# A change to a kernel

A Trainium2 kernel in raw Bass. Each change is traced through the code before it is run; then its result is given, and at the end why.

## The inputs

From the reference program:

~~~python
D_MODEL = 1024
BATCH = 1
SEQ = 512
DEPTH = 1
DEC_BATCH = 1
DEC_SEQ = 32
PAST_LEN = 128
CHUNK = 64
QBLOCK = 128
H_D = 4
DK_D = 64
DV_D = 128
H_R = 4
DK_R = 128
DV_R = 128
MIX_WIDTH = H_D * DV_D + H_R * DV_R
IN_COLS = 2 * H_D * 2 * DK_D + H_D * DV_D + 2 * H_R * DK_R + 2 * H_R * DV_R
N_MEM = 256
H_X = 4
HD_X = D_MODEL // H_X
PEER_HEADS = 8
N_KEYS = 128
N_EXPERTS = N_KEYS * N_KEYS
PEER_TOPK = 16
D_KEY = 256
PEER_BLOCK = 256
EPS = 1e-6
kernel_name = 'hybrid_diffattn_retnet_peer_stream_step'
_drawn_inputs = setup_inputs
def setup_inputs(seed: int = 0) -> dict:
    key = jax.random.key(seed)
    ks = jax.random.split(key, 32)
    nrm = lambda k, shape, s: jax.random.normal(k, shape, jnp.float32) * s
    gain = lambda k, shape: 1.0 + 0.01 * jax.random.normal(k, shape, jnp.float32)
    return {
        'x_prompt': nrm(ks[0], (BATCH, SEQ, D_MODEL), 1.0),
        'x_sample': nrm(ks[1], (DEC_BATCH, DEC_SEQ, D_MODEL), 1.0),
        'mem_prompt': nrm(ks[2], (BATCH, N_MEM, D_MODEL), 1.0),
        'cache_da_k': nrm(ks[3], (DEPTH, DEC_BATCH, PAST_LEN, H_D, 2, DK_D), 1.0),
        'cache_da_v': nrm(ks[4], (DEPTH, DEC_BATCH, PAST_LEN, H_D, DV_D), 1.0),
        'state_ret': nrm(ks[5], (DEPTH, DEC_BATCH, H_R, DK_R, DV_R), 1.0),
        'cache_mem_k': nrm(ks[6], (DEPTH, DEC_BATCH, N_MEM, H_X, HD_X), 1.0),
        'cache_mem_v': nrm(ks[7], (DEPTH, DEC_BATCH, N_MEM, H_X, HD_X), 1.0),
        'g_mix': gain(ks[8], (DEPTH, D_MODEL)),
        'w_in': nrm(ks[9], (DEPTH, D_MODEL, IN_COLS), D_MODEL ** -0.5),
        'lam_q1': nrm(ks[10], (DEPTH, DK_D), 0.1),
        'lam_k1': nrm(ks[11], (DEPTH, DK_D), 0.1),
        'lam_q2': nrm(ks[12], (DEPTH, DK_D), 0.1),
        'lam_k2': nrm(ks[13], (DEPTH, DK_D), 0.1),
        'g_da': gain(ks[14], (DEPTH, H_D, DV_D)),
        'g_ret': gain(ks[15], (DEPTH, H_R, DV_R)),
        'w_out': nrm(ks[16], (DEPTH, MIX_WIDTH, D_MODEL), MIX_WIDTH ** -0.5),
        'g_cross': gain(ks[17], (DEPTH, D_MODEL)),
        'g_mem': gain(ks[18], (DEPTH, D_MODEL)),
        'w_xq': nrm(ks[19], (DEPTH, D_MODEL, D_MODEL), D_MODEL ** -0.5),
        'w_xk': nrm(ks[20], (DEPTH, D_MODEL, D_MODEL), D_MODEL ** -0.5),
        'w_xv': nrm(ks[21], (DEPTH, D_MODEL, D_MODEL), D_MODEL ** -0.5),
        'w_xo': nrm(ks[22], (DEPTH, D_MODEL, D_MODEL), D_MODEL ** -0.5),
        'g_ffn': gain(ks[23], (DEPTH, D_MODEL)),
        'w_pq': nrm(ks[24], (DEPTH, D_MODEL, PEER_HEADS * D_KEY), D_MODEL ** -0.5),
        'peer_k1': nrm(ks[25], (DEPTH, PEER_HEADS, N_KEYS, D_KEY // 2), (D_KEY // 2) ** -0.5),
        'peer_k2': nrm(ks[26], (DEPTH, PEER_HEADS, N_KEYS, D_KEY // 2), (D_KEY // 2) ** -0.5),
        'peer_u': nrm(ks[27], (DEPTH, N_EXPERTS, D_MODEL), D_MODEL ** -0.5),
        'peer_v': nrm(ks[28], (DEPTH, N_EXPERTS, D_MODEL), PEER_HEADS ** -0.5),
        'g_final': gain(ks[29], (D_MODEL,)),
    }
def setup_inputs(seed=0):
    import zlib
    import numpy as np
    out = dict(_drawn_inputs(seed))
    spreads = {}
    factors = {'g_mix': 2.877,
     'lam_q1': 5.719,
     'g_da': 19.953,
     'g_ret': 5.601,
     'g_cross': 8.0,
     'g_mem': 5.785,
     'g_ffn': 29.264,
     'g_final': 34.167,
     'cache_da_k': 7.273,
     'cache_da_v': 8.0}
    for name, (base, spread) in spreads.items():
        noise = np.random.default_rng([zlib.crc32(name.encode()), seed]).standard_normal(out[name].shape)
        drawn = base * np.exp(spread * noise) if base else spread * noise
        out[name] = __import__('jax').numpy.asarray(drawn.astype(out[name].dtype))
    for name, factor in factors.items():
        out[name] = (out[name] * factor).astype(out[name].dtype)
    return out
~~~

## The kernel

This version passes the check below. Parts that the changes do not touch are left out, as marked.

~~~python
from contextlib import ExitStack
import numpy as np
import concourse.bass as bass
from concourse import mybir
ALU = mybir.AluOpType
ACT = mybir.ActivationFunctionType
AX_X = mybir.AxisListType.X
F32 = mybir.dt.float32
F32R = mybir.dt.float32r
BF16 = mybir.dt.bfloat16
U32 = mybir.dt.uint32
P = 128
D = 1024
C = D // P
TP, TS = 512, 32
T = TP + TS
HT = T // 2
TILES = [(0, 128), (128, 128), (256, 128), (384, 128), (512, 32)]
NT = len(TILES)
HEADS = 4
DK = 64
PAST = 128
CHUNK = 64
MEM = 256
# ... lines 25 to 32 left out
NPAR = 8
QD, KD, VD, QR, KR, VR, GR = range(7)
# ... lines 35 to 37 left out
SLOTS = 7
# ... lines 39 to 41 left out
def block_number(i, b):
    return i * 7 + {QD: 0, KD: 1, VD: 2, KR: 3, QR: 4, VR: 5, GR: 6}[b]
HALF_SLOT = {QD: 0, KD: 1, VD: 0, KR: 1, QR: 0, VR: 0, GR: 1}
# ... lines 45 to 49 left out
S_MV1, S_QD, S_KD, S_VD = range(4)
RAW_SLOT = {QD: S_QD, KD: S_KD, VD: S_VD, QR: S_QR, KR: S_KR, VR: S_VR, GR: S_GR}
# ... lines 52 to 56 left out
NG = TS
ND = 384
NTD = ND // P
# ... lines 60 to 79 left out
STEPS = P // KG
# ... lines 81 to 85 left out
class Plan:
    def __init__(self, nc, start):
        self.nc, self.end, self.start_of = nc, start, {}
    def place(self, name, shape, dt=F32):
        at = -(-self.end // 32) * 32
        self.start_of[name] = at
        self.end = at + (2 if dt == BF16 else 4) * int(np.prod(shape[1:]))
        return self.nc.alloc_sbuf_tensor_at(name, shape, dt, offset=at)
class Steps:
    def __init__(self, eng, sem):
        self.eng, self.sem, self.here = eng, sem, 0
# ... lines 97 to 99 left out
    def link(self, ins):
        ins.then_inc(self.sem, 1)
        self.here += 1
        self.eng.wait_ge(self.sem, self.here)
def encoder_step(nc, d):
    with ExitStack() as whole:
        def sem(name):
            return whole.enter_context(nc.semaphore(name))
        plan = Plan(nc, nc.sbuf_base)
        xT = plan.place("xT", [P, C, T])
        sq = plan.place("sq", [P, 2, T])
        sq_sum = plan.place("sq_sum", [P, T])
        rms = plan.place("rms", [P, T])
        ident = plan.place("ident", [P, P])
        ones = plan.place("ones", [P, P])
        eps = plan.place("eps", [P, 2])
        gains = plan.place("gains", [P, 5, C])
        par = plan.place("par", [P, HEADS, NPAR])
        iota = plan.place("iota", [P, P])
        table = plan.place("table", [P, 1])[:]
        lam_in = plan.place("lam_in", [P, 4, DK])
        lam = plan.place("lam", [P, 4])
        rcol = plan.place("rcol", [P, NT])
        wring = plan.place("wring", [P, SLOTS, C, P])
        bank = [whole.enter_context(nc.psum_tensor(f"bank{b}", [P, 512], F32)) for b in range(8)]
        x_landed = [sem(f"x_landed{p}") for p in range(4)]
        const_landed = sem("const_landed")
        w_landed = [sem(f"w_landed{s}") for s in range(SLOTS)]
# ... lines 128 to 133 stand in the diff
        in_done, in_taken = sem("in_done"), sem("in_taken")
# ... lines 135 to 146 left out
        wo_done, wo_taken = sem("wo_done"), sem("wo_taken")
        xo_done, xo_taken = sem("xo_done"), sem("xo_taken")
        mem_landed = sem("mem_landed")
        x_done, x_taken = sem("x_done"), sem("x_taken")
# ... lines 151 to 155 left out
            sem("xt_taken"), sem("xpv_ready"), sem("xpv_taken"))
# ... lines 157 to 163 stand in the diff
        sc_ready, sc_taken = sem("sc_ready"), sem("sc_taken")
        dif_ready, gexp_ready, head_ready = sem("dif_ready"), sem("gexp_ready"), sem("head_ready")
# ... lines 166 to 172 stand in the diff
        ag_landed = [sem("ag_landed0"), sem("ag_landed1")]
# ... lines 174 to 185 left out
        hs = [halves.place(n, [P, C, T], F32R) for n in ("h_hi", "h_lo")]
        us01 = [halves.place(n, [P, 2, C, P], F32R) for n in ("u_hi", "u_lo")]
        front = Plan(nc, halves.end)
        def fr(name, shape, dt=F32):
            return front.place(name, shape, dt)
        dist = fr("dist", [P, TP])
        dist_s = fr("dist_s", [P, PAST + TS])
        decay = fr("decay", [P, HEADS, P])
        cross_scale = fr("cross_scale", [P, HEADS, P])
        mixedT = fr("mixedT", [P, C, T])
        memT = fr("memT", [P, C, MEM])
        memn = fr("memn", [P, C, MEM])
        hp = fr("hp", [P, NPAR])
        qdT, kdT, qrT, krT, grT = (fr(n, [P, T]) for n in ("qdT", "kdT", "qrT", "krT", "grT"))
        vd, vr, kn = (fr(n, [P, NT, P]) for n in ("vd", "vr", "kn"))
        ck, cv, st_in = fr("ck", [P, PAST]), fr("cv", [P, P]), fr("st_in", [P, P])
        S = fr("S", [P, 2, 2, TP])
# ... lines 203 to 205 left out
        sqo = fr("sqo", [P, T])
        rmo = fr("rmo", [P, T])
# ... lines 208 to 217 left out
        vT = xqT[:, 0]
# ... lines 219 to 224 stand in the diff
        assert front.end <= ZEROS_AT
        zeros = Plan(nc, ZEROS_AT).place("zeros", [P, ZW])
        first = Plan(nc, halves.end)
        us23 = [first.place(n, [P, 2, C, P], F32R) for n in ("u_hi_2", "u_lo_2")]
        us = [[us01[k][:, q] for q in range(2)] + [us23[k][:, q] for q in range(2)] for k in range(2)]
# ... lines 230 to 263 left out
        ret.end = max(ret.end, late_at + 56 * 1024)
# ... lines 265 to 307 left out
        def half(h):
# ... lines 309 to 320 stand in the diff
        def made(i, u):
            return i * TURN + (U_FIRST + u + 1)
        def room(i, u):
# ... lines 324 to 329 stand in the diff
            eng.wait_ge(st_stored, 32 + 32 * HEADS)
# ... lines 331 to 333 left out
        def _(sp):
            for s in (*act_stored, kd_stored, mk_stored, mv_stored):
# ... lines 336 to 352 stand in the diff
            turn_weights(0, GR, S_GR)
# ... lines 354 to 359 left out
            def after(s, n):
# ... lines 361 to 367 stand in the diff
                sp.dma_start(d["vds_out"][h], vd[0:TS, 4]).then_inc(vd_stored, 16)
# ... lines 369 to 385 left out
            split(block_number(0, KD))
# ... lines 387 to 393 stand in the diff
                turn_weights(i + 1, KD, S_KD)
# ... lines 395 to 427 left out
                clear(i * 12 + 11)
# ... lines 429 to 435 stand in the diff
            split(block_number(last, KR))
            weights(2, d["w_out"][1])
            sp.wait_ge(in_done, made(last, U_MK0))
# ... lines 439 to 599 left out
        def _(pool):
            def low(n, slot, dst, hi):
                pool.wait_ge(hi_ready, n + 1)
# ... lines 603 to 613 stand in the diff
                    pool.tensor_tensor(to[1][:, c], mixedT[:, c], to[0][:, c].bitcast(F32),
                                       ALU.subtract).then_inc(mixed_low, 1)
# ... lines 616 to 632 stand in the diff
                    low_mixed(0, MIXED_EARLY, hs)
# ... lines 634 to 712 left out
            for n, c in enumerate(SQ_POOLED):
                pool.wait_ge(sq_ready, C * NORM_FINAL + c + 1)
                if n == 0:
                    pool.tensor_copy(sq_sum2[:], sq[:, 0, 0:TP]).then_inc(sq_pooled, 1)
                else:
                    pool.wait_ge(sq_pooled, n)
# ... lines 719 to 760 stand in the diff
                    for h in range(2):
                        m = product(outs[h][:, 0:HT], slot, c, h, c == 0, c == C - 1, of)
                        if c == C - 1:
                            m.then_inc(done, 1)
                    if free and c < C - 1:
                        m.then_inc(chunk_free, 1)
            def project(i, b, free, first=0):
                halves_ready(block_number(i, b))
                for h in range(2):
                    pe.wait_ge(in_taken, free + h)
                    for c in range(C):
                        m = product(bank[(first + h) % 2][:, 0:HT], HALF_SLOT[b], c, h, c == 0, c == C - 1)
                    m.then_inc(in_done, 1)
# ... lines 774 to 838 left out
            def sums(src, ready_sem, value, done):
                pe.wait_ge(ready_sem, value)
# ... lines 841 to 847 stand in the diff
                project(i, QR, room(i, U_QR), first=U_QR)
# ... lines 849 to 866 left out
# ... lines 867 to 872 stand in the diff
                    m = pe.transpose(out, krT[:, tile_cols(t)], ident[:])
                m.then_inc(in_done, 2)
# ... lines 875 to 912 left out
# ... lines 913 to 926 stand in the diff
# ... lines 927 to 951 left out
# ... lines 952 to 958 stand in the diff
                halves_ready(N_XQ + (turn * 2 + b))
# ... lines 960 to 1034 left out
            def unit(n, j, h, slot):
                pe.wait_ge(unit_taken, n * 2 + (h + 1))
                out = bank[(2 * j + h + 2) % 4][:, 0:HT]
                for c in range(C):
                    m = product(out, slot, c, h, c == 0, c == C - 1)
                m.then_inc(unit_done, 1)
            def two_heads(i, first, last):
                for j in range(2):
                    for s in range(2):
# ... lines 1044 to 1059 stand in the diff
                    pe.wait_ge(pk_landed[j], i * 16 + 16)
# ... lines 1061 to 1072 left out
            def first_products(g, j, pooled):
                pe.wait_ge(hi_ready, g * GROUP + (FRONT + NPQ + j + 1))
                if pooled:
                    pe.wait_ge(lo_ready, g * GROUP + (FRONT + NPQ + j + 1))
                else:
# ... lines 1078 to 1084 stand in the diff
            pe.wait_ge(sc_taken, 1 + PH)
# ... lines 1086 to 1149 left out
        def _(act):
            def squares(chunk, src, n, parity):
                act.wait_ge(sq_used, chunk + 1)
                act.activation(sq[:, parity, 0:n], src, ACT.Square).then_inc(sq_ready, 1)
# ... lines 1154 to 1168 stand in the diff
            LOADS = {QD: (32, 16), KD: (32, 16), VD: (32, 16), QR: (32, 16), KR: (32, 32),
                     VR: (16, 16), GR: (16, 16)}
# ... lines 1171 to 1180 stand in the diff
                for m in range(C):
                    if blocks[m] is not None:
                        act.wait_ge(done, 2 * (m + 1))
                        split_high(*blocks[m], m % 2)
                    act.wait_ge(taken, 2 * m + 4)
                    act.activation(to[0][:, m], xT[:, m], ACT.Copy, scale=gains[:, k, m:m + 1]).then_inc(xh_ready, 1)
                    squares(C * k + m, xT[:, m], T, m % 2)
            for s, n in ((in_taken, 2), (at_taken, 1), (ro_copied, 1), (drms_ready, 1), (xe_ready, 1),
# ... lines 1189 to 1207 stand in the diff
            def unit_T(n, dst, fn=ACT.Copy, scale=1.0, first=0):
# ... lines 1209 to 1216 stand in the diff
                    keys = (t + 1) * P if t < 4 else PAST + TS
# ... lines 1218 to 1273 left out
                act.wait_ge(in_done, made(i, U_KT + 1))
                act.wait_ge(par_ready, i + 1)
                act.activation(kn[:, 0:4].rearrange("p t n -> p (t n)"), bank[0][:], ACT.Copy,
# ... lines 1277 to 1282 stand in the diff
                act.activation(sqo[:], od[:], ACT.Square).then_inc(dsq_ready, 1)
# ... lines 1284 to 1315 left out
                else:
                    for h in range(2):
# ... lines 1318 to 1334 stand in the diff
            blocks = [((b + 1) % 4, 16 * (2 * HEADS + 1 + b // 4)) for b in range(2, C)]
# ... lines 1336 to 1402 left out
            def two_heads(i, first, last):
                for j in range(2):
                    for s in range(2):
# ... lines 1406 to 1412 left out
                        for h in range(2):
                            act.wait_ge(unit_done, i * 8 + (4 + 2 * b + h + 1))
                            act.activation(qpT[:, s, half(h)], bank[(2 * b + h + 2) % 4][:, 0:HT],
# ... lines 1416 to 1425 stand in the diff
                    if first and j == 0:
                        act.wait_ge(rcol_ready, 2)
# ... lines 1428 to 1514 left out
            act.activation(rms[:, TP:T], bank[1][:, 0:NG], ACT.Sqrt, scale=1.0 / D,
                           bias=eps[:, 0:1]).then_inc(rms_s_ready, 1)
# ... lines 1517 to 1550 stand in the diff
                                  ALU.subtract).then_inc(last_low, 1)
            for s, n in ((s_taken, 1), (pv_taken, 2), (mixed_ready, 2), (wo_taken, 2), (xo_taken, 2),
                         (xpv_taken, 2)):
                dve.sem_inc(s, n)
# ... lines 1555 to 1576 stand in the diff
                dve.sem_inc(par_ready, 1)
# ... lines 1578 to 1607 left out
                for t in range(NT):
                    biased(t)
                    if t >= 2:
# ... lines 1611 to 1617 stand in the diff
                dve.tensor_tensor(qs[:, TP:T], qrT[:, TP:T], cross_scale[:, i, 0:TS], ALU.mult)
# ... lines 1619 to 1667 left out
                dve.wait_ge(gate_ready, i + 1)
                dve.tensor_tensor(mixedT[:, HEADS + i], ro[:], grT[:], ALU.mult).then_inc(mixed_ready, 1)
# ... lines 1670 to 1680 stand in the diff
                        dve.wait_ge(done, 2 * b + h + 1)
                        x = xT[:, b, half(h)]
                        dve.tensor_tensor(x, bank[h][:, 0:HT], x, ALU.add).then_inc(taken, 1)
                    for c in ([b - 1] if b else []) + ([b] if b == C - 1 else []):
                        low_of_x(k, highs, c, to)
                        add_squares(C * k + c, T, c % 2)
# ... lines 1687 to 1693 stand in the diff
                dve.wait_ge(x_taken, turn * 4 + 2 * b + 2 + 2)
                dve.tensor_tensor(xqT[:, b], (qrT, krT)[b][:], rms[:], ALU.mult).then_inc(xq_ready, 1)
# ... lines 1696 to 1731 left out
# ... lines 1732 to 1738 stand in the diff
            dve.wait_ge(rcol_ready, 1)
            dve.reciprocal(rcol[:, 0:NT - 1], rcol[:, 0:NT - 1])
            dve.reciprocal(rcol[0:TS, NT - 1:NT], rcol[0:TS, NT - 1:NT]).then_inc(rcol_ready, 1)
# ... lines 1742 to 1756 left out
            def low(n, s):
                dve.wait_ge(hi_ready, n + (FRONT + NPQ + 1))
                dve.tensor_tensor(us[1][s], wring[:, s], us[0][s].bitcast(F32), ALU.subtract).then_inc(low_ready, 1)
# ... lines 1760 to 1838 left out
            for p in range(PH):
                step.restart()
                for n, cost in enumerate(top_head(p)):
                    if p >= 2:
                        work(cost)
                    if waiting is not None and (n == 3 * NT - 1 if waiting == 0 else lows >= GROUP * EXP_AFTER[waiting] + 2):
                        finished(waiting)
# ... lines 1846 to 1854 stand in the diff
                    dve.sem_inc(dif_ready, 1)
                    waiting, unit = unit, unit + 1
# ... lines 1857 to 1998 left out
    par = np.zeros((P, HEADS, NPAR))
# ... lines 2000 to 2004 left out
    par = par.astype(np.float32)
# ... lines 2006 to 2016 left out
    outs = {
        "y": (P, C, T), "kd_out": (HEADS, P, T), "vd_out": (HEADS, P, 4, P), "vds_out": (HEADS, TS, P),
        "st_out": (HEADS, 2, P, P), "mk_out": (HEADS, P, 2, MEM), "mv_out": (HEADS, P, 2, MEM),
    }
# ... lines 2021 to 2041 left out
~~~

## The check

Each version is built for the chip and then run in the instruction-level simulator with its race detector on. The run must end, and the outputs must be finite and agree with the reference within bounds. A version can fail by a data race, a semaphore race, a deadlock, NaN or inf, wrong values, a read of memory that it has not written, or a refusal by the build. The simulator fills memory that was never written with NaN and refuses most reads of bytes that still belong to an earlier tile.

## Change 1, to the kernel above

~~~diff
--- before.py
+++ after.py
@@ -128,6 +128,8 @@
         sq_ready, sq_used, rms_ready = sem("sq_ready"), sem("sq_used"), sem("rms_ready")
         sums_ready = sem("sums_ready")
         h_ready = sem("h_ready")
+        gains_landed, half_high, half_low = sem("gains_landed"), sem("half_high"), sem("half_low")
+        inverse_ready, col_ready, scaled = sem("inverse_ready"), sem("col_ready"), sem("scaled")
         vec, passed = sem("vec_steps"), sem("waits_passed")
         lam_ready = sem("lam_ready")
         out_stored = sem("out_stored")
@@ -157,7 +159,6 @@
         mk_stored, mv_stored = sem("mk_stored"), sem("mv_stored")
         unit_done, unit_taken = sem("unit_done"), sem("unit_taken")
         hi_ready, lo_ready = sem("hi_ready"), sem("lo_ready")
-        hc_ready, hhi_ready = sem("hc_ready"), sem("hhi_ready")
         xh_ready, xl_ready, hx_ready, rcol_ready = sem("xh_ready"), sem("xl_ready"), sem("hx_ready"), sem("rcol_ready")
         chunk_free = sem("chunk_free")
         pk_landed = [sem("pk_landed0"), sem("pk_landed1")]
@@ -166,7 +167,7 @@
         zero_ready, zero_landed = sem("zero_ready"), sem("zero_landed")
         scattered = [sem(f"scattered{t}") for t in range(NTD)]
         act_stored = [sem(f"act_stored{j}") for j in range(GROUP)]
-        gate_ready, odd_ready = sem("gate_ready"), sem("odd_ready")
+        gate_ready = sem("gate_ready")
         first_high, first_low = sem("first_high"), sem("first_low")
         mixed_high, mixed_low, last_low = sem("mixed_high"), sem("mixed_low"), sem("last_low")
         wf_ready, whi_ready = sem("wf_ready"), sem("whi_ready")
@@ -219,6 +220,9 @@
         over_mem = Plan(nc, front.start_of["memT"])
         h2 = [over_mem.place("h2_hi", [P, C, T], F32R)]
         assert over_mem.end <= front.start_of["kdT"]
+        over_mixed = Plan(nc, front.start_of["mixedT"])
+        first_vd = [over_mixed.place(n, [P, C, P], F32R) for n in ("vd_hi", "vd_lo")]
+        assert over_mixed.end <= front.start_of["memT"]
         over_S = Plan(nc, front.start_of["S"])
         h2.append(over_S.place("h2_lo", [P, C, T], F32R))
         assert over_S.end <= front.start_of["st"]
@@ -309,12 +313,14 @@
             return slice(h * HT, (h + 1) * HT)
         def tile_cols(t):
             return slice(TILES[t][0], TILES[t][0] + TILES[t][1])
-        CONSTS = [(ident, "ident"), (ones, "ones"), (eps, "eps"), (gains, "gains"), (par, "par"),
-                  (iota, "iota"), (lam_in, "lam"), (dist, "dist"), (decay, "decay"),
-                  (cross_scale, "cross_scale")]
+        CONSTS = [(ones, "ones"), (eps, "eps"), (ident, "ident"), (lam_in, "lam"), (par, "par"),
+                  (iota, "iota"), (dist, "dist"), (decay, "decay"), (cross_scale, "cross_scale")]
         NCONST = 16 * (len(CONSTS) + 1)
         NORM_MIX, NORM_MEM, NORM_CROSS, NORM_FFN, NORM_FINAL = range(5)
-        H_FINAL = 2 * C
+        H_FINAL = C
+        HALVES_MIX, HALVES_CROSS, HALVES_FFN, HALVES_FIRST = 0, C, 2 * C, 3 * C
+        SCALED_FIRST, SCALED_TURN = 2, 5
+        S_OF_QR, S_OF_KR, S_OF_GR, S_OF_QD, S_OF_KD = 1, 2, 3, 4, 5
         MIXED_EARLY = [c for c in range(C) if c % HEADS < HEADS - 1]
         MIXED_LAST = [HEADS - 1, 2 * HEADS - 1]
         CROSS_EARLY, CROSS_LAST = list(range(2 * (HEADS - 1))), [2 * HEADS - 2, 2 * HEADS - 1]
@@ -324,6 +330,8 @@
             return i * TURN + (U_FIRST + u + 1)
         def in_sbuf(i, u):
             return i * TURN + (U_FIRST + u + 3)
+        def scaled_of(i, b):
+            return i * SCALED_TURN + (SCALED_FIRST + b)
         def results_stored(eng):
             eng.wait_ge(kd_stored, 16 + 16 * HEADS)
             eng.wait_ge(vd_stored, 32 + 32 * HEADS)
@@ -336,17 +344,22 @@
                 sp.sem_inc(s, 16)
             for s in (vd_stored, st_stored):
                 sp.sem_inc(s, 32)
-            for q in range(4):
+            def load_x(q):
                 sp.dma_start(xT[:, 2 * q:2 * q + 2], d["x"][:, 2 * q:2 * q + 2]).then_inc(x_landed[q], 16)
-            for tile, name in CONSTS:
-                sp.dma_start(tile[:], d[name]).then_inc(const_landed, 16)
-            sp.dma_start(dist_s[0:TS, :], d["dist_s"]).then_inc(const_landed, 16)
             def weights(slot, src):
                 sp.dma_start(wring[:, slot], src).then_inc(w_landed[slot], 16)
             def turn_weights(h, b, slot):
                 weights(slot, d["w_in"][h, b])
-            for b, slot in ((QD, S_QD), (KD, S_KD), (VD, S_VD)):
-                turn_weights(0, b, slot)
+            sp.dma_start(gains[:], d["gains"]).then_inc(gains_landed, 16)
+            load_x(0)
+            turn_weights(0, QD, S_QD)
+            turn_weights(0, KD, S_KD)
+            for q in range(1, 4):
+                load_x(q)
+            for tile, name in CONSTS:
+                sp.dma_start(tile[:], d[name]).then_inc(const_landed, 16)
+            sp.dma_start(dist_s[0:TS, :], d["dist_s"]).then_inc(const_landed, 16)
+            turn_weights(0, VD, S_VD)
             sp.dma_start(memT[:], d["mem"]).then_inc(mem_landed, 16)
             turn_weights(0, QR, S_QR)
             turn_weights(0, VR, S_VR)
@@ -361,7 +374,7 @@
                 sp.wait_ge(s, n)
                 sp.sem_inc(passed, 1)
             def store_differential(h, keys, values):
-                after(in_taken, keys)
+                after(scaled, keys)
                 sp.dma_start(d["kd_out"][h], kdT[:]).then_inc(kd_stored, 16)
                 after(in_taken, values)
                 sp.dma_start(d["vd_out"][h], vd[:, 0:4]).then_inc(vd_stored, 16)
@@ -387,7 +400,7 @@
             turn_weights(0, KR, S_KR)
             split(block_number(0, VD))
             weights(S_MK1, d["w_x"][0, MK + 1])
-            store_differential(0, 2 + 4, 2 + 8)
+            store_differential(0, SCALED_FIRST, 2 + 8)
             sp.wait_ge(zero_ready, 1)
             with sp.Fori(0, HEADS - 1) as i:
                 split(block_number(i, KR))
@@ -429,7 +442,7 @@
                 store_states(i)
                 after(ro_ready, i + 1)
                 head_cache(i + 1)
-                store_differential(i + 1, in_sbuf(i, U_KD + 1), in_sbuf(i, U_VDT + 1))
+                store_differential(i + 1, scaled_of(i, S_OF_KD), in_sbuf(i, U_VDT + 1))
             last = HEADS - 1
             split(block_number(last, QR))
             weights(S_MV1, d["w_x"][last, MV + 1])
@@ -603,11 +616,13 @@
                 pool.tensor_tensor(dst, wring[:, slot], hi.bitcast(F32), ALU.subtract).then_inc(lo_ready, 1)
             def low_block(n, raw, slot):
                 low(n, raw, us[1][slot], us[0][slot])
-            def low_odd(before):
-                for c in range(1, C, 2):
-                    pool.wait_ge(hhi_ready, C * before + c + 1)
-                    pool.tensor_tensor(hs[1][:, c], mixedT[:, c], hs[0][:, c].bitcast(F32),
-                                       ALU.subtract).then_inc(odd_ready, 1)
+            def low_part(slot, dst, high, done, part):
+                pool.wait_ge(*high)
+                pool.tensor_tensor(us[1][dst][:, part], wring[:, slot, part], us[0][dst][:, part].bitcast(F32),
+                                   ALU.subtract).then_inc(done, 1)
+            def scale(tile, filled):
+                pool.wait_ge(in_taken, filled)
+                pool.tensor_tensor(tile[:], tile[:], rms[:], ALU.mult).then_inc(scaled, 1)
             def low_mixed(first, chunks, to):
                 for k, c in enumerate(chunks):
                     pool.wait_ge(mixed_high, first + k + 1)
@@ -616,17 +631,32 @@
             def of_head(i, b):
                 low_block(block_number(i, b), RAW_SLOT[b], HALF_SLOT[b])
             pool.memset(zeros[:], 0).then_inc(zero_ready, 1)
-            for b in (QD, KD, VD, KR, QR):
-                of_head(0, b)
-                if b == QD:
-                    low_odd(0)
+            for n, b in enumerate((QD, KD)):
+                low_part(RAW_SLOT[b], HALF_SLOT[b], (half_high, n + 1), half_low, slice(0, C // 2))
+                low_part(RAW_SLOT[b], HALF_SLOT[b], (hi_ready, n + 1), lo_ready, slice(C // 2, C))
+            low(block_number(0, VD), S_VD, first_vd[1][:], first_vd[0][:])
+            of_head(0, KR)
+            pool.wait_ge(inverse_ready, 1)
+            scale(qdT, 2 + 2)
+            scale(kdT, 2 + 4)
+            of_head(0, QR)
+            def retention(i):
+                of_head(i, VR)
+                scale(qrT, in_sbuf(i, U_QR + 1))
+                of_head(i, GR)
+                scale(krT, in_sbuf(i, U_KR + 1))
             with pool.Fori(0, HEADS - 1) as i:
-                of_head(i, VR)
-                of_head(i, GR)
-                for b in (QD, KD, VD, KR, QR):
-                    of_head(i + 1, b)
-            of_head(HEADS - 1, VR)
-            of_head(HEADS - 1, GR)
+                retention(i)
+                of_head(i + 1, QD)
+                of_head(i + 1, KD)
+                scale(grT, in_sbuf(i, U_GR + 1))
+                of_head(i + 1, VD)
+                scale(qdT, in_sbuf(i, U_QD + 1))
+                scale(kdT, in_sbuf(i, U_KD + 1))
+                of_head(i + 1, KR)
+                of_head(i + 1, QR)
+            retention(HEADS - 1)
+            scale(grT, in_sbuf(HEADS - 1, U_GR + 1))
             for b in range(C):
                 low_block(N_WO + b, (b + 1) % 4, b % 2)
                 if b == 1:
@@ -719,42 +749,32 @@
                     pool.tensor_tensor(sq_sum2[:], sq_sum2[:], sq[:, 0, 0:TP], ALU.add).then_inc(sq_pooled, 1)
         @block.tensor
         def _(pe):
-            def norm_sums(k, n):
+            def norm_sums(k, n, of=sq_sum, by_token=False):
                 pe.wait_ge(sq_used, C * (k + 1) + 2)
                 if k:
                     pe.wait_ge(rms_ready, k)
                 if n == T:
-                    pe.matmul(bank[6][:, 0:HT], ones[:], sq_sum[:, 0:HT], start=True, stop=True)
-                    m = pe.matmul(bank[7][:, 0:HT], ones[:], sq_sum[:, HT:T], start=True, stop=True)
+                    pe.matmul(bank[6][:, 0:HT], ones[:], of[:, 0:HT], start=True, stop=True)
+                    m = pe.matmul(bank[7][:, 0:HT], ones[:], of[:, HT:T], start=True, stop=True)
                 else:
-                    m = pe.matmul(bank[6][:, 0:n], ones[:], sq_sum[:, 0:n], start=True, stop=True)
-                if k != NORM_FFN:
-                    m.then_inc(sums_ready, 1)
+                    m = pe.matmul(bank[6][:, 0:n], ones[:], of[:, 0:n], start=True, stop=True)
+                if by_token:
+                    for t in range(NT):
+                        rows = TILES[t][1]
+                        m = pe.matmul(bank[7][0:rows, HT + t:HT + t + 1], of[:, tile_cols(t)],
+                                      ones[:, 0:1], start=True, stop=True)
+                m.then_inc(sums_ready, 1)
             pe.sem_inc(unit_done, 4)
-            pe.wait_ge(const_landed, NCONST)
-            norm_sums(NORM_MIX, T)
             def passes(out, whi, wlo, xhi, xlo, first, last):
                 pe.matmul(out, whi, xhi, start=first, stop=False)
                 pe.matmul(out, whi, xlo, start=False, stop=False)
                 return pe.matmul(out, wlo, xhi, start=False, stop=last)
-            def chunk_normed(k, before, c):
-                if c % 2:
-                    pe.wait_ge(odd_ready, C // 2 * before + (c + 1) // 2)
-                else:
-                    pe.wait_ge(h_ready, C * k + c + 2)
             def halves_ready(n):
                 pe.wait_ge(hi_ready, n + 1)
                 pe.wait_ge(lo_ready, n + 1)
             def product(out, slot, c, h, first, last, of=hs):
                 return passes(out, us[0][slot][:, c], us[1][slot][:, c], of[0][:, c, half(h)],
                               of[1][:, c, half(h)], first, last)
-            def as_normed(outs, slot, k, before, done):
-                for c in range(C):
-                    chunk_normed(k, before, c)
-                    for h in range(2):
-                        m = product(outs[h][:, 0:HT], slot, c, h, c == 0, c == C - 1)
-                        if c == C - 1:
-                            m.then_inc(done, 1)
             def as_split(outs, slot, before, done, of, free=False):
                 for c in range(C):
                     pe.wait_ge(xl_ready, before + c + 1)
@@ -841,7 +861,7 @@
                 pe.matmul(bank[6][:, 0:HT], ones[:], src[:, 0:HT], start=True, stop=True)
                 pe.matmul(bank[7][:, 0:HT], ones[:], src[:, HT:T], start=True, stop=True).then_inc(done, 1)
             def mixer_turn(i, last):
-                pe.wait_ge(in_taken, in_sbuf(i, -5))
+                pe.wait_ge(scaled, scaled_of(i, 0))
                 pe.wait_ge(ro_copied, i + 1)
                 scores(i, 0)
                 memory_keys(i, U_MK0, S_MK0)
@@ -867,6 +887,7 @@
                 memory_values(i, 1, S_MV1, i * 32 + 32)
                 turn(i, 4)
                 pe.wait_ge(in_taken, room(i, U_KT + 1))
+                pe.wait_ge(scaled, scaled_of(i, S_OF_KR))
                 for t in range(NT):
                     rows = TILES[t][1]
                     out = bank[0][:, t * P:(t + 1) * P] if t < 4 else bank[1][0:rows, 0:P]
@@ -913,14 +934,37 @@
                 sums(sqo, dsq_ready, i * 2 + 2, dss_ready)
                 if not last:
                     turn_values(in_sbuf(i, U_VD + 1), room(i, U_VDT + 1))
-            halves_ready(block_number(0, QD))
-            pe.wait_ge(in_taken, 2)
-            as_normed(bank[0:2], HALF_SLOT[QD], NORM_MIX, 0, in_done)
-            project(0, KD, 3)
-            norm_sums(NORM_MEM, MEM)
-            project(0, VD, 5)
+            def begin_chunk(n, c):
+                if c == 0:
+                    pe.wait_ge(half_high, n + 1)
+                    pe.wait_ge(half_low, n + 1)
+                elif c == C // 2:
+                    halves_ready(n)
+                pe.wait_ge(xl_ready, HALVES_MIX + c + 1)
+                for h in range(2):
+                    m = product(bank[2 * n + h][:, 0:HT], n, c, h, c == 0, c == C - 1)
+                    if c == C - 1:
+                        m.then_inc(in_done, 1)
+            begin_chunk(0, 0)
+            begin_chunk(0, 1)
+            begin_chunk(1, 0)
+            begin_chunk(1, 1)
+            for c in range(2, C):
+                if c == C - 1:
+                    pe.wait_ge(const_landed, NCONST)
+                    norm_sums(NORM_MIX, T, by_token=True)
+                begin_chunk(0, c)
+                begin_chunk(1, c)
+            halves_ready(block_number(0, VD))
+            for h in range(2):
+                pe.wait_ge(in_taken, 3 + h)
+                for c in range(C):
+                    m = passes(bank[h][:, 0:HT], first_vd[0][:, c], first_vd[1][:, c], hs[0][:, c, half(h)],
+                               hs[1][:, c, half(h)], c == 0, c == C - 1)
+                m.then_inc(in_done, 1)
+            norm_sums(NORM_MEM, MEM, of=sqo)
             turn_values(2 + 6, 8)
-            pe.wait_ge(h_ready, 2 * C)
+            pe.wait_ge(h_ready, C)
             def output_unit(n, taken, done, b, slot, h, chunks, last_ready, of):
                 halves_ready(b + n)
                 pe.wait_ge(taken, b * 2 + (h + 1))
@@ -952,7 +996,7 @@
             mixer_turn(HEADS - 1, True)
             output_projection(N_WO, wo_taken, wo_done, MIXED_EARLY, MIXED_READY, hs)
             halves_ready(N_XQ)
-            as_split(bank[2:4], 0, 0, x_done, h2)
+            as_split(bank[2:4], 0, HALVES_CROSS, x_done, h2)
             norm_sums(NORM_CROSS, T)
             def query_unit(turn, k):
                 b, h = k // 2, k % 2
@@ -1044,16 +1088,11 @@
                         n, outs = i * 4 + (2 * j + s), bank[2:4] if s == 0 else bank[0:2]
                         halves_ready(n + FRONT)
                         if first and j == 0 and s == 0:
-                            as_split(outs, 0, C, unit_done, hs)
-                            norm_sums(NORM_FFN, T)
-                            for t in range(NT):
-                                rows = TILES[t][1]
-                                m = pe.matmul(bank[7][0:rows, HT + t:HT + t + 1], sq_sum[:, tile_cols(t)],
-                                              ones[:, 0:1], start=True, stop=True)
-                            m.then_inc(sums_ready, 1)
+                            as_split(outs, 0, HALVES_FFN, unit_done, hs)
+                            norm_sums(NORM_FFN, T, by_token=True)
                         elif last and j == 1 and s == 1:
                             pe.wait_ge(unit_taken, n * 2 + 2)
-                            as_split(outs, 1, C, unit_done, hs, free=True)
+                            as_split(outs, 1, HALVES_FFN, unit_done, hs, free=True)
                         else:
                             for h in range(2):
                                 unit(n, 2 * j + s, h, s)
@@ -1078,7 +1117,7 @@
                     pe.wait_ge(low_ready, g * GROUP + (j + 1 - POOL_TILES))
                 if pooled and j == 0:
                     pe.wait_ge(unit_taken, NPQ * 2 + 2)
-                    as_split(bank[2:4], 0, 2 * C, unit_done, hs)
+                    as_split(bank[2:4], 0, HALVES_FIRST, unit_done, hs)
                 else:
                     for h in range(2):
                         unit(g * GROUP + (NPQ + j), j, h, j)
@@ -1154,15 +1193,21 @@
             def roots(k, n):
                 if k == NORM_FFN:
                     act.wait_ge(xq_ready, 2 * HEADS)
-                elif k:
-                    act.wait_ge(h_ready, C * k)
+                elif k == NORM_CROSS:
+                    act.wait_ge(scaled, scaled_of(HEADS - 1, S_OF_GR))
                 act.wait_ge(sums_ready, k + 1)
+                to = rmo if k == NORM_MEM else rms
                 a = None
                 for h in range(2 if n == T else 1):
                     w = min(n, HT)
-                    a = act.activation(rms[:, h * HT:h * HT + w], bank[6 + h][:, 0:w], ACT.Sqrt, scale=1.0 / D,
+                    a = act.activation(to[:, h * HT:h * HT + w], bank[6 + h][:, 0:w], ACT.Sqrt, scale=1.0 / D,
                                        bias=eps[:, 0:1])
                 a.then_inc(rms_ready, 1)
+            def token_roots(done):
+                for rows, t in ((slice(0, P), slice(0, NT - 1)), (slice(0, TS), slice(NT - 1, NT))):
+                    a = act.activation(rcol[rows, t], bank[7][rows, HT + t.start:HT + t.stop], ACT.Sqrt,
+                                       scale=1.0 / D, bias=eps[rows, 0:1])
+                a.then_inc(done, 1)
             def split_high(slot, landed, dst_slot):
                 act.wait_ge(w_landed[slot], landed)
                 act.activation(us[0][dst_slot], wring[:, slot], ACT.Copy).then_inc(hi_ready, 1)
@@ -1171,10 +1216,6 @@
             def high_of_head(i, b):
                 per_head, first = LOADS[b]
                 split_high(RAW_SLOT[b], i * per_head + first, HALF_SLOT[b])
-            def high_halves(k):
-                for c in range(C):
-                    act.wait_ge(hc_ready, C * k + c + 1)
-                    act.activation(hs[0][:, c], mixedT[:, c], ACT.Copy).then_inc(hhi_ready, 1)
             def high_mixed(c, to=hs):
                 act.activation(to[0][:, c], mixedT[:, c], ACT.Copy).then_inc(mixed_high, 1)
             def output_highs(k, taken, done, blocks, to):
@@ -1189,19 +1230,25 @@
                          (x_taken, 2), (xt_taken, 1),
                          (unit_taken, 4), (sc_taken, 1)):
                 act.sem_inc(s, n)
-            for c in range(C):
-                if c % 2 == 0:
-                    act.wait_ge(x_landed[c // 2], 16)
-                squares(C * NORM_MIX + c, xT[:, c], T, c % 2)
-                if c == 0:
-                    act.activation(table, table, ACT.Sqrt)
+            act.wait_ge(sq_used, 2)
+            act.activation(table, table, ACT.Sqrt)
+            def high_of_x(c):
+                act.activation(hs[0][:, c], xT[:, c], ACT.Copy, scale=gains[:, NORM_MIX, c:c + 1]).then_inc(xh_ready, 1)
+            def high_part(b, part, done):
+                act.activation(us[0][HALF_SLOT[b]][:, part], wring[:, RAW_SLOT[b], part], ACT.Copy).then_inc(done, 1)
+            act.wait_ge(gains_landed, 16)
+            for q in range(C // 2):
+                act.wait_ge(x_landed[q], 16)
+                high_of_x(2 * q)
+                high_of_x(2 * q + 1)
+                if q < 2:
+                    b = (QD, KD)[q]
+                    act.wait_ge(w_landed[RAW_SLOT[b]], 16)
+                    high_part(b, slice(0, C // 2), half_high)
+                    high_part(b, slice(C // 2, C), hi_ready)
+                squares(C * NORM_MIX + 2 * q, xT[:, 2 * q], T, 0)
+                squares(C * NORM_MIX + 2 * q + 1, xT[:, 2 * q + 1], T, 1)
             act.wait_ge(const_landed, NCONST)
-            roots(NORM_MIX, T)
-            high_of_head(0, QD)
-            high_halves(0)
-            high_of_head(0, KD)
-            act.wait_ge(lam_ready, 1)
-            act.activation(lam[:, 2:4], lam[:, 0:2], ACT.Exp).then_inc(lam_ready, 1)
             def unit(n, dst, src, fn=ACT.Copy, scale=1.0):
                 act.wait_ge(in_done, n)
                 act.activation(dst, src, fn, scale=scale).then_inc(in_taken, 1)
@@ -1209,8 +1256,12 @@
                 for h in range(2):
                     unit(n + h, dst[:, half(h)], bank[(first + h) % 2][:, 0:HT], fn, scale)
             def unit_rows(n, dst):
-                unit(n, dst[:, 0:4].rearrange("p t n -> p (t n)"), bank[0][:])
-                unit(n + 1, dst[0:TS, 4], bank[1][0:TS, 0:P])
+                act.wait_ge(in_done, n + 1)
+                for t in range(NT - 1):
+                    a = act.activation(dst[:, t], bank[0][:, tile_cols(t)], ACT.Copy, scale=rcol[:, t:t + 1])
+                a.then_inc(in_taken, 1)
+                act.activation(dst[0:TS, NT - 1], bank[1][0:TS, 0:P], ACT.Copy,
+                               scale=rcol[0:TS, NT - 1:NT]).then_inc(in_taken, 1)
             def mixer_turn(i, last):
                 def exps(t):
                     rows = TILES[t][1]
@@ -1277,6 +1328,7 @@
                                scale=hp[:, TAIL:TAIL + 1])
                 act.activation(kn[0:TS, 4], bank[1][0:TS, 0:P], ACT.Copy,
                                scale=hp[0:TS, TAIL_S:TAIL_S + 1]).then_inc(in_taken, 2)
+                act.wait_ge(scaled, scaled_of(i, S_OF_GR))
                 act.activation(grT[:], grT[:], ACT.Silu).then_inc(gate_ready, 1)
                 act.activation(table, eps[:, 0:1], ACT.Sqrt)
                 act.wait_ge(pv_taken, (i + 1) * NT + 2)
@@ -1318,17 +1370,24 @@
                         act.wait_ge(mixed_ready, 2 + 2 * HEADS + h)
                         act.activation(hs[0][:, MIXED_LAST[1], half(h)], mixedT[:, MIXED_LAST[1], half(h)],
                                        ACT.Copy).then_inc(mixed_high if h else first_high, 1)
+            act.wait_ge(w_landed[S_VD], 16)
+            act.activation(first_vd[0][:], wring[:, S_VD], ACT.Copy).then_inc(hi_ready, 1)
+            roots(NORM_MIX, T)
+            token_roots(col_ready)
             unit_T(1, qdT)
-            high_of_head(0, VD)
+            for h in range(2):
+                unit(3 + h, kdT[:, half(h)], bank[2 + h][:, 0:HT])
+            high_of_head(0, KR)
             act.wait_ge(mem_landed, 16)
             for c in range(C):
                 squares(C * NORM_MEM + c, memT[:, c], MEM, c % 2)
-            unit_T(3, kdT)
-            high_of_head(0, KR)
+            unit_T(5, vT)
             roots(NORM_MEM, MEM)
-            unit_T(5, vT)
             high_of_head(0, QR)
+            act.wait_ge(col_ready, 2)
             unit_rows(7, vd)
+            act.wait_ge(lam_ready, 1)
+            act.activation(lam[:, 2:4], lam[:, 0:2], ACT.Exp).then_inc(lam_ready, 1)
             with act.Fori(0, HEADS - 1) as i:
                 mixer_turn(i, False)
             mixer_turn(HEADS - 1, True)
@@ -1416,10 +1475,7 @@
                                            ACT.Copy).then_inc(unit_taken, 1)
                         if first and b == 0:
                             roots(NORM_FFN, T)
-                            for rows, t in ((slice(0, P), slice(0, NT - 1)), (slice(0, TS), slice(NT - 1, NT))):
-                                a = act.activation(rcol[rows, t], bank[7][rows, HT + t.start:HT + t.stop], ACT.Sqrt,
-                                                   scale=1.0 / D, bias=eps[rows, 0:1])
-                            a.then_inc(rcol_ready, 1)
+                            token_roots(rcol_ready)
                         if last and b == 3:
                             act.activation(hs[0][:, C - 1], hx[C - 1], ACT.Copy).then_inc(xh_ready, 1)
                     act.wait_ge(sc_ready, i * 2 + (j + 1))
@@ -1517,34 +1573,23 @@
         @block.vector
         def _(dve):
             step = Steps(dve, vec)
-            def add_squares(chunk, n, parity):
+            def add_squares(chunk, n, parity, to=sq_sum):
                 dve.wait_ge(sq_ready, chunk + 1)
-                dve.tensor_tensor(sq_sum[:, 0:n], sq_sum[:, 0:n], sq[:, parity, 0:n], ALU.add).then_inc(sq_used, 1)
+                dve.tensor_tensor(to[:, 0:n], to[:, 0:n], sq[:, parity, 0:n], ALU.add).then_inc(sq_used, 1)
                 dve.wait_ge(sq_used, chunk + 3)
             def no_squares():
                 step.link(dve.memset(sq_sum[:], 0))
-            def normed(k, src, dst, n):
-                dve.wait_ge(rms_ready, k + 1)
-                step.link(dve.reciprocal(rms[:, 0:n], rms[:, 0:n]))
+            def low_of_x(k, highs, c, to):
+                dve.wait_ge(xh_ready, highs + c + 1)
+                dve.scalar_tensor_tensor(out=to[1][:, c], in0=xT[:, c], scalar=gains[:, k, c:c + 1],
+                                         in1=to[0][:, c].bitcast(F32), op0=ALU.mult,
+                                         op1=ALU.subtract).then_inc(xl_ready, 1)
+            def normed_memory():
+                dve.wait_ge(rms_ready, NORM_MEM + 1)
+                step.link(dve.reciprocal(rmo[:, 0:MEM], rmo[:, 0:MEM]))
                 for c in range(C):
-                    dve.scalar_tensor_tensor(out=dst[:, c], in0=src[:, c], scalar=gains[:, k, c:c + 1],
-                                             in1=rms[:, 0:n], op0=ALU.mult, op1=ALU.mult).then_inc(h_ready, 1)
-                if k != NORM_FINAL:
-                    no_squares()
-            def normed_halves(k, before):
-                dve.wait_ge(rms_ready, k + 1)
-                step.link(dve.reciprocal(rms[:], rms[:]))
-                def low_half(c):
-                    dve.wait_ge(hhi_ready, C * before + c + 1)
-                    dve.tensor_tensor(hs[1][:, c], mixedT[:, c], hs[0][:, c].bitcast(F32),
-                                      ALU.subtract).then_inc(h_ready, 2)
-                for c in range(C):
-                    if c >= 2 and c % 2 == 0:
-                        low_half(c - 2)
-                    dve.scalar_tensor_tensor(out=mixedT[:, c], in0=xT[:, c], scalar=gains[:, k, c:c + 1],
-                                             in1=rms[:], op0=ALU.mult, op1=ALU.mult).then_inc(hc_ready, 1)
-                low_half(C - 2)
-                no_squares()
+                    dve.scalar_tensor_tensor(out=memn[:, c], in0=memT[:, c], scalar=gains[:, NORM_MEM, c:c + 1],
+                                             in1=rmo[:, 0:MEM], op0=ALU.mult, op1=ALU.mult).then_inc(h_ready, 1)
             def low_last(c, high, to):
                 dve.wait_ge(mixed_high, high)
                 dve.tensor_tensor(to[1][:, c], mixedT[:, c], to[0][:, c].bitcast(F32),
@@ -1555,22 +1600,30 @@
             step.link(dve.memset(table, 1.0))
             dve.sem_inc(sq_used, 2)
             no_squares()
-            for c in range(C):
-                add_squares(C * NORM_MIX + c, T, c % 2)
+            step.link(dve.memset(sqo[:, 0:MEM], 0))
+            dve.wait_ge(gains_landed, 16)
+            for c in range(0, C, 2):
+                low_of_x(NORM_MIX, HALVES_MIX, c, hs)
+                low_of_x(NORM_MIX, HALVES_MIX, c + 1, hs)
+                add_squares(C * NORM_MIX + c, T, 0)
+                add_squares(C * NORM_MIX + c + 1, T, 1)
             dve.wait_ge(const_landed, NCONST)
             for m in range(2):
                 a = dve.tensor_tensor_reduce(out=lam_in[:, 2 * m], in0=lam_in[:, 2 * m], in1=lam_in[:, 2 * m + 1],
                                              scale=1.0, scalar=0.0, op0=ALU.mult, op1=ALU.add,
                                              accum_out=lam[:, m:m + 1])
             a.then_inc(lam_ready, 1)
-            normed_halves(NORM_MIX, 0)
+            dve.wait_ge(col_ready, 1)
+            dve.reciprocal(rcol[:, 0:NT - 1], rcol[:, 0:NT - 1])
+            dve.reciprocal(rcol[0:TS, NT - 1:NT], rcol[0:TS, NT - 1:NT]).then_inc(col_ready, 1)
+            dve.reciprocal(rms[:], rms[:]).then_inc(inverse_ready, 1)
+            no_squares()
+            for c in range(C):
+                add_squares(C * NORM_MEM + c, MEM, c % 2, to=sqo)
+            normed_memory()
             dve.wait_ge(lam_ready, 2)
             step.link(dve.tensor_tensor(lam[:, 0:1], lam[:, 3:4], lam[:, 2:3], ALU.subtract))
             step.link(dve.tensor_scalar(lam[:, 0:1], lam[:, 0:1], -LAM_INIT, None, ALU.add))
-            dve.wait_ge(mem_landed, 16)
-            for c in range(C):
-                add_squares(C * NORM_MEM + c, MEM, c % 2)
-            normed(NORM_MEM, memT, memn, MEM)
             def mixer_turn(i, last):
                 step.restart()
                 step.link(dve.tensor_copy(hp[:], par[:, i]))
@@ -1611,7 +1664,7 @@
                         output(t - 2)
                     combined(t)
                 output(3)
-                dve.wait_ge(in_taken, in_sbuf(i, U_QR + 1))
+                dve.wait_ge(scaled, scaled_of(i, S_OF_QR))
                 dve.tensor_tensor(qs[:, 0:TP].rearrange("p (c n) -> p c n", c=4),
                                   qrT[:, 0:TP].rearrange("p (c n) -> p c n", c=4),
                                   cross_scale[:, i][:, None, :].to_broadcast([P, 4, P]), ALU.mult)
@@ -1670,11 +1723,6 @@
             with dve.Fori(0, HEADS - 1) as i:
                 mixer_turn(i, False)
             mixer_turn(HEADS - 1, True)
-            def low_of_x(k, highs, c, to):
-                dve.wait_ge(xh_ready, highs + c + 1)
-                dve.scalar_tensor_tensor(out=to[1][:, c], in0=xT[:, c], scalar=gains[:, k, c:c + 1],
-                                         in1=to[0][:, c].bitcast(F32), op0=ALU.mult,
-                                         op1=ALU.subtract).then_inc(xl_ready, 1)
             def residual(k, done, taken, highs, to):
                 for b in range(C):
                     for h in range(2):
@@ -1687,7 +1735,7 @@
             def inverse_rms(k):
                 dve.wait_ge(rms_ready, k + 1)
                 step.link(dve.reciprocal(rms[:], rms[:]))
-            residual(NORM_CROSS, wo_done, wo_taken, 0, h2)
+            residual(NORM_CROSS, wo_done, wo_taken, HALVES_CROSS, h2)
             inverse_rms(NORM_CROSS)
             no_squares()
             def queries(turn, b):
@@ -1732,7 +1780,7 @@
             cross_head(HEADS - 1, True)
             for k, c in enumerate(CROSS_LAST):
                 low_last(c, C + len(CROSS_EARLY) + k + 1, h2)
-            residual(NORM_FFN, xo_done, xo_taken, C, hs)
+            residual(NORM_FFN, xo_done, xo_taken, HALVES_FFN, hs)
             results_stored(dve)
             step.restart()
             inverse_rms(NORM_FFN)
@@ -1846,9 +1894,9 @@
                         waiting = None
                 if p == 1:
                     for c in range(C):
-                        dve.wait_ge(xh_ready, 2 * C + c + 1)
+                        dve.wait_ge(xh_ready, HALVES_FIRST + c + 1)
                         dve.tensor_tensor(hs[1][:, c], hx[c], hs[0][:, c].bitcast(F32), ALU.subtract).then_inc(xl_ready, 1)
-                    dve.wait_ge(xl_ready, 3 * C)
+                    dve.wait_ge(xl_ready, HALVES_FIRST + C)
                     no_squares()
                 if p + 1 == EXP_HEADS[unit][1]:
                     assert waiting is None and lows <= GROUP * EXP_AFTER[unit] + 4
~~~

### Trace

1. The hunks in diff order.
- Semaphores: six are added (`gains_landed`, `half_high`, `half_low`, `inverse_ready`, `col_ready`, `scaled`); `hc_ready`, `hhi_ready` and `odd_ready` go.
- `first_vd` is laid over `mixedT`.
- Constants: `gains` leaves `CONSTS`; `H_FINAL` becomes C; `HALVES_*` and `SCALED_*` are new.
- SP: loads are reordered, and the kd store waits on `scaled`.
- Pool: QD and KD lows are made in two parts, and five in-place multiplications by `rms` per head are added.
- PE: chunked QD and KD go into banks 0 to 3, token sums into bank 7, VD reads `first_vd`, and the memory sums read `sqo`.
- ACT: highs come straight from `xT`; `token_roots` and `rmo` are used; `unit_rows` scales by `rcol`; Silu waits on `scaled`.
- DVE: lows come from `xT`, memory squares go to `sqo`, and the reciprocals and lambda move.

2. Space of `first_vd`. Two tiles of 8*128*4 = 4096 bytes per partition make 8192, inside `mixedT` at 8*544*4 = 17408. ACT writes the high after `w_landed[S_VD]` 16. Pool writes the low after `hi_ready` 3, and PE reads after `halves_ready(2)`. Could a mixer write to `mixedT` come too early? Turn 0's output needs scores, which wait for `scaled` 2. It also needs `vd`, which comes from `vT`, whose units wait for `in_done` 5 and 6, the last reads of `first_vd`. Ordered.

3. Constants count. `CONSTS` has 9 entries, so `NCONST` is 160, and 9 loads plus `dist_s` give 10*16. ACT and DVE both wait `gains_landed` 16 before using `gains`. `eps` is first read in `roots`, after `const_landed`; PE waits for it before `ones` at c = 7. Agrees.

4. Start on ACT and DVE. DVE links the memset of `table`, then adds 2 to `sq_used`; ACT waits for 2 before its Sqrt on `table`. For q=0, ACT makes highs 0 and 1 (`xh_ready` 2), the QD parts, then squares 0 and 1, waiting `sq_used` 1 and 2. DVE makes lows 0 and 1, then adds, reaching 4. For q=1, squares 2 and 3 need 3 and 4. For q=3, squares 6 and 7 need 7 and 8, after six chunks were added. No cycle: DVE needs only highs and squares that ACT issues earlier. DVE's reads of `xT` are ordered through `xh_ready`, which follows ACT's `x_landed` wait.

5. Split weights. ACT raises `half_high` 1, `hi_ready` 1, then 2 and 2 for KD. Pool mirrors with `half_low` and `lo_ready`. `begin_chunk(n, 0)` waits n+1 on both half semaphores; c = 4 waits n+1 on the full ones. `HALF_SLOT` of QD and KD is 0 and 1, equal to n. May a weight slot be reloaded while Pool reads the first half? On Pool each core takes the next instruction only after its own share, so completion of the second part on all cores covers the first part.

6. PE counts. At c = 7 QD raises `in_done` to 1 and 2, KD to 3 and 4. ACT takes banks 0, 1 at 1, 2 and banks 2, 3 at 3, 4, bringing `in_taken` from 2 to 6. VD waits 3 for bank 0 and 4 for bank 1, exactly after their reads. VD makes 5 and 6, and `vT` brings `in_taken` to 8, the argument of `turn_values(2 + 6, 8)`. `unit_rows(7, vd)` waits `in_done` 8 and raises `in_taken` to 10, which `store_differential` waits for as 2 + 8. The body of `turn_values` is left out; its single room value of 8 frees both banks.

7. Reuse of split slots. ACT's KR high overwrites slot 1 only after KD's `in_done` 4. QR's high overwrites slot 0 after QD's 2. Pool's lows follow those highs. Closed by `unit(3 + h, ...)` preceding `high_of_head(0, KR)`.

8. PSUM sums. `norm_sums(NORM_MIX)` waits `sq_used` 10, all eight chunks added. Token matmuls with start=True clear bank 7's bits; the Trainium skill's PSUM page says bits, not data, so the finished HT sums remain. The last token matmul raises `sums_ready`, and PE completes matmuls in order. Could `token_roots` collide with the memory sums? It reads bank 7; the memory sums write bank 6, after `rms_ready` 1. Later writers in turn 0 wait for `scaled` 2, which follows ACT units placed after `token_roots`. No collision found.

9. Inverses. `token_roots` raises `col_ready` to 1; DVE inverts `rcol` to reach 2, then inverts `rms` and raises `inverse_ready`. Pool waits for the latter; ACT waits `col_ready` 2 before its first `rcol` read. DVE's `no_squares` follows `col_ready` 1, hence after PE's reads of `sq_sum`. `roots(NORM_CROSS)` waits for the last head's `scaled` before replacing `rms`.

10. Memory norm. `sqo` is zeroed under a link, eight adds bring `sq_used` to 18, and PE waits for 18. `rmo` is rooted by ACT and inverted by DVE after `rms_ready` 2. `h_ready` ends at 8, matching PE's wait for C. `sq_sum` was cleared once after the first norm and not used again before the residual, so losing the later clear is harmless. DVE's removed `mem_landed` wait is covered through `sq_ready`. Lambda: ACT's Exp comes after `unit_rows`; nothing it needs waits for lambda.

11. `scaled` counts. Before the turns it is 2. Turn 0 makes QR 3, KR 4, GR 5, next QD 6, next KD 7. `scaled_of(0, S_OF_KD)` is 2+5 = 7 and `scaled_of(1, 0)` is 7. The last turn ends at 15+2+3 = 20, `scaled_of(3, 3)`. The KT transposes wait for KR, qs for QR, Silu for GR. GpSimd gets SBUF operands only.

12. Can Pool and ACT block each other? `scale(grT, ...)` stands behind `of_head(i + 1, KD)`, which waits for KD's next high; ACT waits for GR's scale before Silu. This hangs if ACT makes that high after Silu. ACT's per-head lines are left out. The slots suggest the place: GR and next KD share slot 1, so the high can follow GR's unit as KR's follows KD's. Pool's order of lows and scales matches such a pipeline. No printed line shows the cycle.

13. Arithmetic and tails. `hs` now holds x times gain without 1/rms; the transposed results get `rms` by column, multiplied in place in SBUF by Pool, and value rows get `rcol` by token, as the scale of ACT's copy from the bank to SBUF. The five transposed tiles and both value tiles are covered. `xh_ready` and `xl_ready` run 0, 8, 16, 24 in four uses, and every printed wait shifted. `sums_ready` still counts one per norm.

14. Weighing. No printed count disagrees. The riskiest new access is `first_vd` under `mixedT`, closed by `in_done` 6 before `vT`; the remaining risk is the unseen ACT order of step 12. The forecast is a pass.

Verdict before the run: it passes the check (chance of passing: 77 in 100).

### Result

The version passed the check.

## Why change 1 passed

A near version failed with a data race:

~~~text
RaceCondition: Single-core race (core 0)
READ(table_59) without proper synchronization with prior op WRITE(table_59) which is DVE instruction #1, but this READ is only synchronized with DVE instructions through #0.
Prior Instruction I-9315 : DVE Memset out=[dt.float32@table_59_set:[[1, 128], [1, 1]]] mode=Const constant=1065353216  update:S[vec_steps]++1
Current Instruction I-7685 : ACT Activation out=[dt.float32@table_59_set:[[1, 128], [1, 1]]] in=[dt.float32@table_59_set:[[1, 128], [1, 1]], 0, 1, 0] func=ActivationFunctionType.Sqrt 
~~~

From that version to this one:

~~~diff
--- before.py
+++ after.py
@@ -221,4 +221,7 @@
         h2 = [over_mem.place("h2_hi", [P, C, T], F32R)]
         assert over_mem.end <= front.start_of["kdT"]
+        over_mixed = Plan(nc, front.start_of["mixedT"])
+        first_vd = [over_mixed.place(n, [P, C, P], F32R) for n in ("vd_hi", "vd_lo")]
+        assert over_mixed.end <= front.start_of["memT"]
         over_S = Plan(nc, front.start_of["S"])
         h2.append(over_S.place("h2_lo", [P, C, T], F32R))
@@ -632,5 +635,5 @@
                 low_part(RAW_SLOT[b], HALF_SLOT[b], (half_high, n + 1), half_low, slice(0, C // 2))
                 low_part(RAW_SLOT[b], HALF_SLOT[b], (hi_ready, n + 1), lo_ready, slice(C // 2, C))
-            of_head(0, VD)
+            low(block_number(0, VD), S_VD, first_vd[1][:], first_vd[0][:])
             of_head(0, KR)
             pool.wait_ge(inverse_ready, 1)
@@ -953,5 +956,11 @@
                 begin_chunk(0, c)
                 begin_chunk(1, c)
-            project(0, VD, 3)
+            halves_ready(block_number(0, VD))
+            for h in range(2):
+                pe.wait_ge(in_taken, 3 + h)
+                for c in range(C):
+                    m = passes(bank[h][:, 0:HT], first_vd[0][:, c], first_vd[1][:, c], hs[0][:, c, half(h)],
+                               hs[1][:, c, half(h)], c == 0, c == C - 1)
+                m.then_inc(in_done, 1)
             norm_sums(NORM_MEM, MEM, of=sqo)
             turn_values(2 + 6, 8)
@@ -1222,4 +1231,5 @@
                          (unit_taken, 4), (sc_taken, 1)):
                 act.sem_inc(s, n)
+            act.wait_ge(sq_used, 2)
             act.activation(table, table, ACT.Sqrt)
             def high_of_x(c):
@@ -1361,5 +1371,6 @@
                         act.activation(hs[0][:, MIXED_LAST[1], half(h)], mixedT[:, MIXED_LAST[1], half(h)],
                                        ACT.Copy).then_inc(mixed_high if h else first_high, 1)
-            high_of_head(0, VD)
+            act.wait_ge(w_landed[S_VD], 16)
+            act.activation(first_vd[0][:], wring[:, S_VD], ACT.Copy).then_inc(hi_ready, 1)
             roots(NORM_MIX, T)
             token_roots(col_ready)
~~~

The change lifts `act.activation(table, table, ACT.Sqrt)` to the head of ACT's work. In the kernel before it, the Sqrt followed the first `squares`, whose `act.wait_ge(sq_used, chunk + 1)` with chunk 0 waited for 1. `sq_used` first becomes non-zero by `dve.sem_inc(sq_used, 2)`, which DVE issues after `step.link(dve.memset(table, 1.0))` has waited for the memset's own completion. So that wait ordered the Sqrt behind the memset without naming `table`.

Once the Sqrt stands before every `squares`, it loses that cover. The near version had no wait there. Its message names the DVE Memset of `table_59` (`update:S[vec_steps]++1`) as the unsynchronised prior write, and the ACT Sqrt as the read, ordered only through DVE instruction #0. The passing version adds `act.wait_ge(sq_used, 2)` directly before the Sqrt. Only the initial increment precedes any `add_squares`, so 2 means that the memset has finished. DVE reaches it without needing ACT, so no cycle forms.

The deciding rule, that engines are ordered only through semaphores, is in the Trainium skill's architecture page; the message applies it to this pair.

On a chip. No chip run of this version is shown, and a pass in the simulator leaves that open.

The trace in hindsight. The forecast was right. Step 4 decided it: "ACT waits for 2 before its Sqrt on `table`" closes the pair that the near version's message names. Step 14 called `first_vd` the riskiest access; step 2 closed it with `in_done` 5 and 6, though most of the mixer lines that write `mixedT` are left out. Step 6 rested on the unseen body of `turn_values`, step 12 on a guess at ACT's unseen order of highs, and step 13's coverage of all later tiles partly on left-out lines. The pass settles step 12 for the simulator: the loop completes, so Pool and ACT do not block each other there.

To carry over. When an instruction is moved to the front of an engine's work, check whether the wait it used to follow, even one meant for another buffer, was what ordered it behind another engine's write.
